# A change to a kernel

A Trainium2 kernel in raw Bass. Each change is traced through the code before it is run; then its result is given, and at the end why.

## The inputs

From the reference program:

~~~python
D_MODEL = 1024
BATCH = 1
SEQ = 256
DEPTH = 1
RW_HEAD_DIM = 64
RW_WIDTH = D_MODEL // 2
RW_HEADS = RW_WIDTH // RW_HEAD_DIM
RW_DECAY_RANK = 64
RW_ICLR_RANK = 64
RW_GATE_RANK = 128
RW_GN_EPS = 64e-5
RET_QK_DIM = 64
RET_QK_WIDTH = D_MODEL // 2
RET_HEADS = RET_QK_WIDTH // RET_QK_DIM
RET_V_DIM = 2 * RET_QK_DIM
RET_V_WIDTH = RET_HEADS * RET_V_DIM
RET_CHUNK = 128
ROPE_BASE = 10000.0
RET_GN_EPS = 1e-5
D_FF = 2816
CONV_WIDTH = 3
RMS_EPS = 1e-6
RW_SIZES = (RW_WIDTH, RW_WIDTH, RW_WIDTH, RW_DECAY_RANK, RW_ICLR_RANK, RW_GATE_RANK)
RET_SIZES = (RET_QK_WIDTH, RET_QK_WIDTH, RET_V_WIDTH, RET_V_WIDTH)
RW_COLS = sum(RW_SIZES)
RET_COLS = sum(RET_SIZES)
IN_SIZES = (RW_COLS, RET_COLS, D_MODEL, D_MODEL)
IN_COLS = sum(IN_SIZES)
DEPTH_2 = 2
N_A_LAYERS = DEPTH_2 // 2
N_B_LAYERS = DEPTH_2 - N_A_LAYERS
SSM_EXPAND = 2
D_INNER = SSM_EXPAND * D_MODEL
SSM_HEAD_DIM = 64
SSM_HEADS = D_INNER // SSM_HEAD_DIM
SSM_GROUPS = 4
SSM_HPG = SSM_HEADS // SSM_GROUPS
def setup_inputs(seed=0):
    out = dict(first_inputs(seed))
    for name, value in second_inputs(seed + 1).items():
        if name != "x":
            out[name + "_2"] = value
    return out
def setup_inputs(seed=0):
    import zlib
    import numpy as np
    out = dict(_drawn_inputs(seed))
    spreads = {}
    factors = {'rw_w2': 8.0,
     'rw_lnx_b': 8.0,
     'ffn_conv_b': 6.115,
     'ssm_conv_b_2': 3.968,
     'kv_norm_w_2': 8.0,
     'k_norm_w_2': 8.0,
     'attn_norm_w_2': 8.0,
     'q_norm_w_2': 8.0,
     'attn_sinks_2': 34.393,
     'ple_norm_w_2': 8.0}
    for name, (base, spread) in spreads.items():
        noise = np.random.default_rng([zlib.crc32(name.encode()), seed]).standard_normal(out[name].shape)
        drawn = base * np.exp(spread * noise) if base else spread * noise
        out[name] = jnp.asarray(drawn.astype(out[name].dtype))
    for name, factor in factors.items():
        out[name] = (out[name] * factor).astype(out[name].dtype)
    return out
~~~

## The kernel

This version passes the check below. Parts that the changes do not touch are left out, as marked.

~~~python
from contextlib import ExitStack
import numpy as np
import concourse.bass as bass
from concourse import mybir
F32 = mybir.dt.float32
F32R = mybir.dt.float32r
I32 = mybir.dt.int32
ALU = mybir.AluOpType
ACT = mybir.ActivationFunctionType
AX = mybir.AxisListType
P = 128
D = 1024
KT = D // P
T = 256
NEG = -1.0e30
# ... lines 16 to 32 left out
    before = np.where(col > row, 0.0, NEG)
# ... lines 34 to 45 left out
RW = (6, 2, 3, 0, 1, 4, 5)
def weight_units():
    out = []
    def turned(name, w, c0, cols, first=0):
        for j in range(first, cols // 256):
            out.append((f"{name}{j}", w, 0, KT, c0 + 256 * j, 256))
    def rows(name, w, c0):
        for half in range(2):
            out.append((f"{name}.{half}", w, 4 * half * P, 4, c0, 512))
# ... lines 55 to 115 left out
def build(nc, io, out, where, ncols):
    ctx = ExitStack()
    with ctx:
# ... lines 119 to 121 left out
        def sem(name):
            if name not in sems:
                sems[name] = ctx.enter_context(nc.semaphore(name))
            return sems[name]
# ... lines 126 to 130 left out
        cols = sb("cols", [P, 512])
# ... lines 132 to 134 left out
        postw = sb("postw", [P, D])
        rowp = sb("rowp", [P, 64 + 64 + 16 + 32 * 3])
        h = sb("h", [P, 2, D])
        xT = (sb("xT_upper", [P, KT, T], F32R), sb("xT_lower", [P, KT, T], F32R))
# ... lines 139 to 158 left out
        def sm(at, *shape):
            n = int(np.prod(shape))
            v = small[:, at:at + n]
            if len(shape) == 2:
                v = v.rearrange("p (a b) -> p a b", a=shape[0])
            if len(shape) == 3:
                v = v.rearrange("p (a b c) -> p a b c", a=shape[0], b=shape[1])
            return v
        def two(at, at2, *shape):
            return ar(at, *shape, of=split_arena), ar(at2, *shape, of=split_arena)
        hs = ar(0, 2, D)
        tmph = hs
# ... lines 171 to 186 left out
        yrwT = two(15376, 12304, 4, T)
        vr, gr = h, ar(2048, 2, D)
        sg = ar(21520, 2, 2, D)
# ... lines 190 to 192 left out
        orow = ar(13328, 2, D)
# ... lines 194 to 200 stand in the diff
        xbc = ar(6144, 24, T)
        cbm = postw[:, :].rearrange("p (a b) -> p a b", a=2)
# ... lines 203 to 213 left out
        xT2 = two(20480, 22528, KT, T)
# ... lines 215 to 223 left out
        ao = ar(21504, 2, D)
        aoT = two(9216, 11264, KT, T)
        ssq, rstd = sm(0, 4), sm(4, 4)
# ... lines 227 to 230 left out
        nacs = sm(136, 2, 32)
        ang, cosd, sind = sm(520, 4, 32), sm(648, 4, 64), sm(904, 4, 64)
# ... lines 233 to 238 stand in the diff
        keep = sm(1308, 14)
# ... lines 240 to 246 left out
        colat, at = {}, 0
# ... lines 248 to 252 left out
        def pc(name, j, r0=0):
            a = colat[(name, r0)] + j
            return cols[:, a:a + 1]
        def pcs(name, n, r0=0):
# ... lines 257 to 284 left out
        def take(pe, key, bank):
            if uses[bank]:
                pe.wait_ge(psum_emptied[bank], uses[bank])
            uses[bank] += 1
            use_of[key] = (bank, uses[bank])
            return PS[bank]
        def fill(ins, key):
            ins.then_inc(psum_full[use_of[key][0]], 1)
        def full(eng, key):
            bank, n = use_of[key]
            eng.wait_ge(psum_full[bank], n)
            return PS[bank]
        def empty(ins, key):
            ins.then_inc(psum_emptied[use_of[key][0]], 1)
        def emptied(eng, *keys):
            for key in keys:
                bank, n = use_of[key]
                eng.wait_ge(psum_emptied[bank], n)
# ... lines 303 to 309 stand in the diff
        block = ctx.enter_context(nc.Block())
        @block.tensor
        def _(pe):
            mm = pe.matmul
            def turns(key, bank, ins):
                ps = take(pe, key, bank)
                for j, a in enumerate(ins):
# ... lines 317 to 324 stand in the diff
                                                               for j in range(4)])
            def mm3(out, a, b, start, stop):
                mm(out, a[0], b[0], start=start, stop=False)
                mm(out, a[0], b[1], start=False, stop=False)
                return mm(out, a[1], b[0], start=False, stop=stop)
            def unit(name):
                n = index[name]
                pe.wait_ge(lowers, n + 1)
                return tiles(part(upper, PARTS, n), n), tiles(part(lower, LOADS, n), n)
            def both(x, *at):
                return x[0][at], x[1][at]
            def used(name, last=None, key=None):
                if key is None:
                    used_count[0] += 1
                    last.then_inc(units_used, 1)
                    unit_done[index[name]] = (units_used, used_count[0])
                else:
                    unit_done[index[name]] = (psum_full[use_of[key][0]], use_of[key][1])
            every = slice(None)
            def turned(name, keys, banks, norm=None):
                w = unit(name)
                for c in range(2):
# ... lines 347 to 374 stand in the diff
                    if ready:
                        ready(2 * half + i + 1)
# ... lines 377 to 381 left out
                used(f"{name}.{half}", *((last,) if half == 0 else (None, keys[1])))
            def rows(name, keys, banks, x, ready=None):
# ... lines 384 to 389 stand in the diff
                pe.wait_ge(sem(f"stage_landed{g}"), 16 * len(STAGES[g]))
# ... lines 391 to 596 left out
            def o_turns(i):
                pe.wait_ge(sem("o_rows"), i + 1)
                for q in range(2):
                    turns(("oT", i, q), 4 + 2 * i + q,
# ... lines 601 to 615 stand in the diff
                    b = 4 * ((j + 1) % 2) + 2 * v
# ... lines 617 to 623 stand in the diff
                for i in range(2):
# ... lines 625 to 679 left out
            def carried(g):
                emptied(pe, ("sst", g))
                ps = take(pe, ("yo", g), 6)
                fill(mm(ps[:, :], xbc[:, 20 + g, P:2 * P], ss0[:, g, :], start=True, stop=True), ("yo", g))
            def group_turns(g, i):
# ... lines 685 to 708 stand in the diff
            turns(("bR",), 5, [xbc[:, 16 + g, 0:P] for g in range(4)])
# ... lines 710 to 732 left out
            for z, (g, n, hf) in enumerate(STEPS):
# ... lines 734 to 745 left out
                if z % 4 == 2:
# ... lines 747 to 764 stand in the diff
                    for i in range(2):
                        ps = take(pe, ("pp", m, f, i), 4 + 2 * f + i)
                        for k in range(2):
                            last = mm3(ps[:, :], both(pT, every, k, slice(i * P, i * P + P)),
# ... lines 769 to 785 stand in the diff
                rows_half(f"ain{j}", half, ps[j], [("ain", j, i) for i in range(2)], xT)
# ... lines 787 to 832 left out
            for z in range(len(UNITS)):
# ... lines 834 to 841 left out
# ... lines 842 to 850 stand in the diff
            xr = io["x"].rearrange("o (i p) d -> p (o i) d", p=P)
            for i in range(2):
                sp.dma_start(h[:, i, :], xr[:, i, :]).then_inc(sem(f"x_landed{i}"), 16)
                if i == 0:
                    sp.dma_start(ident, io["table"][:, 0:P]).then_inc(sem("ident_landed"), 16)
            for n, (name, w, r0, nk, c0, width) in enumerate(units):
                if n == 2:
                    sp.dma_start(consts[:, P:ncols], io["table"][:, P:ncols]).then_inc(sem("consts_landed"), 16)
                w, _, layer = w.partition(":")
                src = io[w][int(layer or 0)] if len(io[w].shape) == 3 else io[w]
                if n >= LOADS:
                    sp.wait_ge(*unit_done[n - LOADS])
# ... lines 863 to 871 stand in the diff
                at = 0
                for name, r0, n in parts:
# ... lines 874 to 882 left out
                    pool.dma_start(stage[at:at + n, g, :], src[r0:r0 + n, :]).then_inc(sem(f"stage_landed{g}"), 16)
# ... lines 884 to 911 left out
            pool.wait_ge(sem("h_ready"), 2)
            spread_row(postw[:, :], io["norm_ffn_post"][0], "postw_landed")
            for m in range(2):
                pool.wait_ge(sem("h_ready" if m else "yz_ready"), 8)
# ... lines 916 to 918 left out
        def _(act):
            chain = [0]
            def link(ins):
                chain[0] += 1
                ins.then_inc(sem("act_chain"), 1)
                act.wait_ge(sem("act_chain"), chain[0])
            A = act.activation
            split_at = [0]
            def split_to(name, more=0):
                while split_at[0] <= min(index[name] + more + PARTS - 2, len(units) - 1):
                    n = split_at[0]
                    act.wait_ge(unit_landed[n % LOADS], 16 * (n // LOADS + 1))
                    part_free(act, n)
                    A(part(upper, PARTS, n), part(loaded, LOADS, n), ACT.Copy).then_inc(uppers, 1)
                    split_at[0] += 1
            def upper_of(dst, key, k0, i, n=4):
# ... lines 935 to 968 stand in the diff
            act.wait_ge(sem("eps_set"), 1)
# ... lines 970 to 975 left out
            def dense(place):
                before, after = quarters[place]
# ... lines 978 to 1078 left out
            def norm_root(count, i, m):
                act.wait_ge(sem("gn_var"), count)
                A(rs8[:, i:m, 0:8], var[:, i:m, 0:8], ACT.Sqrt).then_inc(sem("gn_root"), 1)
# ... lines 1082 to 1087 left out
            A(yrwT[0][:, :, :], yrw[:, :, :], ACT.Copy).then_inc(sem("yrwT_upper"), 1)
# ... lines 1089 to 1094 left out
                    split_to(f"{name}.{r // 4 - 1}", 2)
# ... lines 1096 to 1110 stand in the diff
                    A(actT[0][:, 2 * j + c, :], acc[:, j % 2, c, :], ACT.Copy).then_inc(sem("actT_upper"), 1)
            for j in range(11):
# ... lines 1113 to 1123 left out
                for c in range(2):
# ... lines 1125 to 1135 stand in the diff
            def x_rows(q):
                for i in range(2):
                    copy(xs[:, i, 512 * q:512 * q + 512], ("xsT", i, q))
            for c in range(24):
# ... lines 1140 to 1144 left out
                A(cacc[:, c % 4, :], ps[:, 0:T], ACT.Identity, bias=scb(c), scale=scw(3, c)).then_inc(sem("stap0"), 1)
# ... lines 1146 to 1217 left out
            def embedding_upper(m):
# ... lines 1219 to 1242 stand in the diff
                empty(A(dst, ps[:, :], ACT.Copy), key)
            def head_root(count, m):
                act.wait_ge(sem("hn_in"), count)
                A(rs8[:, :, 0:m], var[:, :, 0:m], ACT.Sqrt).then_inc(sem("hn_root"), 1)
# ... lines 1247 to 1273 left out
            for z in range(len(UNITS)):
# ... lines 1275 to 1293 left out
                if z == 10:
# ... lines 1295 to 1302 stand in the diff
            chain = [0]
            def link(ins):
                chain[0] += 1
                ins.then_inc(sem("ve_chain"), 1)
                ve.wait_ge(sem("ve_chain"), chain[0])
            TT, TS, STT = ve.tensor_tensor, ve.tensor_scalar, ve.scalar_tensor_tensor
            mul, add, sub, mx_ = ALU.mult, ALU.add, ALU.subtract, ALU.max
            def bc(a, *shape):
                return a.broadcast_to(list(shape))
            def four(ps, a=4):
                return ps[:, :].rearrange("p (a b) -> p a b", a=a)
            split_at, xl, lowered = [0], [0], [0]
            def split_to(name, more=0):
                while split_at[0] <= min(index[name] + more + PARTS - 2, len(units) - 1):
                    n = split_at[0]
                    ve.wait_ge(uppers, n + 1)
                    TT(part(lower, LOADS, n), part(loaded, LOADS, n), part(upper, PARTS, n).bitcast(F32), sub) \
                        .then_inc(lowers, 1)
                    split_at[0] += 1
            def lower_of(dst, key, k0, i, n=4):
                lowered[0] += 1
                ve.wait_ge(sem("operand_uppers"), lowered[0])
                ps = full(ve, key)
                c = (slice(None), slice(k0, k0 + n), slice(P * i, P * i + P))
                empty(TT(dst[1][c], four(ps, n), dst[0][c].bitcast(F32), sub), key)
            link(ve.memset(eps6, 1e-6))
            ve.nop().then_inc(sem("eps_set"), 1)
            def columns(g):
                m = sum(p[2] for p in STAGES[g])
# ... lines 1332 to 1389 stand in the diff
            link(TS(om[:, :], pcs("rw_k_a", 4), -1.0, 1.0, mul, add))
            ve.nop().then_inc(sem("keep_ready"), 1)
# ... lines 1392 to 1394 left out
            def dense(place):
                before, after = quarters[place]
# ... lines 1397 to 1652 left out
            TT(yrwT[1][:, :, :], yrw[:, :, :], yrwT[0][:, :, :].bitcast(F32), sub).then_inc(sem("yrwT_ready"), 1)
# ... lines 1654 to 1660 left out
                    emptied(ve, (f"rs{f}", i))
# ... lines 1662 to 1689 stand in the diff
                    TT(actT[1][:, 2 * j + c, :], acc[:, j % 2, c, :], actT[0][:, 2 * j + c, :].bitcast(F32), sub) \
                        .then_inc(sem("act_ready"), 1)
            for j in range(11):
# ... lines 1693 to 1708 left out
                for c in range(2):
                    ve.wait_ge(sem("gelu"), 2 * j + c + 1)
# ... lines 1711 to 1720 stand in the diff
            ve.nop().then_inc(sem("masks_ready"), 1)
# ... lines 1722 to 1730 left out
            def step_logs():
# ... lines 1732 to 1734 left out
                TT(adt[:, :, :], dtv[:, :, :], bc(arow.unsqueeze(1), P, 2, 32), mul).then_inc(sem("adt_ready"), 1)
# ... lines 1736 to 1852 left out
            def embedding_lower(m):
                lowered[0] += 1
                ve.wait_ge(sem("operand_uppers"), lowered[0])
# ... lines 1856 to 1877 stand in the diff
                        emptied(ve, ("pg", m, f, i))
# ... lines 1879 to 1881 left out
                        ve.nop().then_inc(sem("ple_used"), 1)
                        TT(h[:, i, c], h[:, i, c], tmph[:, i, c], add).then_inc(sem("out_ready") if m else sem("ple_joined"), 1)
# ... lines 1884 to 1893 stand in the diff
                    link(ve.tensor_reduce(var[:, i, 0:n], sq[:, i, :, :], AX.X, add))
                TS(var[:, :, 0:n], var[:, :, 0:n], scale / 64, scale * 1e-6, mul, add).then_inc(sem("hn_in"), 1)
            def norm_apply(x, n, w, count):
                ve.wait_ge(sem("hn_root"), count)
# ... lines 1898 to 1965 left out
            for z in range(len(UNITS)):
# ... lines 1967 to 1977 left out
                if z == 10:
# ... lines 1979 to 1987 stand in the diff
# ... lines 1988 to 1999 left out
~~~

## The check

Each version is built for the chip and then run in the instruction-level simulator with its race detector on. The run must end, and the outputs must be finite and agree with the reference within bounds. A version can fail by a data race, a semaphore race, a deadlock, NaN or inf, wrong values, a read of memory that it has not written, or a refusal by the build. The simulator fills memory that was never written with NaN and refuses most reads of bytes that still belong to an earlier tile.

## Change 1, to the kernel above

~~~diff
--- before.py
+++ after.py
@@ -194,7 +194,8 @@
         oT = two(17424, 4096, KT, T)
         ro = lora
         mrow, mT = ar(13328, 2, D), two(9232, 11280, KT, T)
-        mtmp = ar(19472, 512)
+        mtmp = ar(19472, 2, 512)
+        squares = ar(13312, 2, 512)
         actT = two(2048, 7680, 22, T)
         acc = ar(13312, 2, 4, T)
         zrow = ar(2048, 2, 2048)
@@ -233,6 +234,7 @@
         angn = sm(1160, 4, 32)
         posf = sm(1288, 4)
         fcol = sm(1292, 4)
+        halfsq = sm(72, 2)
         om = sm(1296, 4)
         den, dsk = sm(1308, 12, 4), sm(1356, 2, 4)
         eps6 = sm(1364, 1)
@@ -303,7 +305,6 @@
         NORMS = ["norm_mix_pre", "norm_ffn_pre", "ssm_norm_w_2", "ple_norm_w_2", "attn_norm_w_2", "ple_norm_w_2"]
         quarters = quarters_before()
         K_DECAY = -float(np.exp(-0.5))
-        norm_keys = lambda n: [("nT", n, i, q) for i in range(2) for q in range(2)]
         STEPS = [(g, n, hf) for g in range(4) for n in range(2) for hf in range(2)]
         UNITS = [(n, u, o, gh) for u in range(2) for n in range(2) for o in range(2) for gh in range(n + 1)]
         HEADS = [4 if n == 0 else 2 for n, _, _, _ in UNITS]
@@ -317,8 +318,8 @@
                     m, n = a.shape
                     last = pe.transpose(ps[0:n, j * P:j * P + m], a, ident[0:m, 0:m])
                 fill(last, key)
-            def norm_turns(n):
-                for i in range(2):
+            def norm_turns(n, tiles=(0, 1)):
+                for i in tiles:
                     pe.wait_ge(sem("rows_scaled"), 2 * n + i + 1)
                     for q in range(2):
                         turns(("nT", n, i, q), (0 if n in (1, 3, 5) else 4) + 2 * i + q, [hs[:, i, P * (4 * q + j):P * (4 * q + j + 1)]
@@ -347,28 +348,32 @@
                     ps = take(pe, keys[c], banks[c])
                     for k in range(KT):
                         if norm is not None and c == 0 and k % 4 == 0:
-                            xT_ready(norm, 2 + k // 2)
+                            xT_ready(norm, 3 + k // 4)
                         last = mm3(ps[:, 0:T], both(w, every, k, slice(c * P, c * P + P)), both(xT, every, k, every),
                                    k == 0, k == KT - 1)
                     fill(last, keys[c])
                 used(name, key=keys[1])
-            def deep_product(name, n, xt, key, banks, before={}):
-                ps = {(i, f): take(pe, (key, i, f), banks + 2 * i + f) for i in range(2) for f in range(2)}
-                for t in range(n):
-                    if t in before:
-                        before[t]()
-                    if t % 2 == 0:
-                        w = unit(f"{name}{t // 2}")
-                    for i in range(2):
-                        for f in range(2):
-                            last = mm3(ps[i, f][:, :], both(xt, every, t, slice(i * P, i * P + P)),
-                                       both(w, every, t % 2, slice(512 * f, 512 * f + 512)), t == 0, t == n - 1)
-                            if t == n - 1:
-                                fill(last, (key, i, f))
-                    if t == n - 1:
-                        used(f"{name}{t // 2}", key=(key, 1, 1))
-                    elif t % 2:
-                        used(f"{name}{t // 2}", last)
+            def deep_product(name, n, xt, key, banks, before={}, lead=0, tail=0):
+                order = ([(t, i) for i in range(2) for t in range(lead)] +
+                         [(t, i) for t in range(lead, n - tail) for i in range(2)] +
+                         [(t, i) for i in range(2) for t in range(n - tail, n)])
+                ps, ws, left = {}, {}, [4] * (n // 2)
+                for t, i in order:
+                    if (t, i) in before:
+                        before[t, i]()
+                    u = t // 2
+                    if u not in ws:
+                        ws[u] = unit(f"{name}{u}")
+                    for f in range(2):
+                        if t == 0:
+                            ps[i, f] = take(pe, (key, i, f), banks + 2 * i + f)
+                        last = mm3(ps[i, f][:, :], both(xt, every, t, slice(i * P, i * P + P)),
+                                   both(ws[u], every, t % 2, slice(512 * f, 512 * f + 512)), t == 0, t == n - 1)
+                        if t == n - 1:
+                            fill(last, (key, i, f))
+                    left[u] -= 1
+                    if left[u] == 0:
+                        used(f"{name}{u}", *((last,) if u < n // 2 - 1 else (None, (key, 1, 1))))
             def rows_half(name, half, ps, keys, x, ready=None):
                 w = unit(f"{name}.{half}")
                 for i in range(2):
@@ -384,6 +389,23 @@
                 ps = [take(pe, keys[i], banks[i]) for i in range(2)]
                 for half in range(2):
                     rows_half(name, half, ps, keys, x, ready)
+            def rows_by_tile(name, keys, banks, x, ready, between=None):
+                ws = [unit(f"{name}.0"), None]
+                for i in range(2):
+                    ps = take(pe, keys[i], banks[i])
+                    for half in range(2):
+                        if between and half and i == 0:
+                            between()
+                        if ws[half] is None:
+                            ws[half] = unit(f"{name}.{half}")
+                        ready(2 * i + half + 1)
+                        for k in range(4):
+                            last = mm3(ps[:, :], both(x, every, 4 * half + k, slice(i * P, i * P + P)),
+                                       both(ws[half], every, k, every), half + k == 0, half == 1 and k == 3)
+                        if half:
+                            fill(last, keys[i])
+                        if i:
+                            used(f"{name}.{half}", *((last,) if half == 0 else (None, keys[1])))
             def xT_ready(n, pieces):
                 pe.wait_ge(sem("xT_lower_ready"), 4 * n + pieces)
             def column_turns(g):
@@ -601,15 +623,21 @@
                           [orow[:, i, P * (4 * q + j):P * (4 * q + j) + P] for j in range(4)])
             pe.wait_ge(sem("yrwT_ready"), 1)
             o_turns(0)
-            deep_product("brw", 4, yrwT, "brw", 0, {3: lambda: o_turns(1)})
-            emptied(pe, *[("oT", i, q) for i in range(2) for q in range(2)])
-            deep_product("bret", 8, oT, "bret", 4)
-            pe.wait_ge(sem("merged"), 1)
-            for i in range(2):
+            deep_product("brw", 4, yrwT, "brw", 0, {(3, 0): lambda: o_turns(1)})
+            def m_turns(i):
+                pe.wait_ge(sem("merged"), i + 1)
                 for q in range(2):
                     turns(("mT", i, q), 2 * i + q, [mrow[:, i, P * (4 * q + j):P * (4 * q + j) + P] for j in range(4)])
-            emptied(pe, *[("mT", i, q) for i in range(2) for q in range(2)])
-            deep_product("wo", 8, mT, "wo", 4)
+            def turned_half(x, i, q):
+                return lambda: emptied(pe, (x, i, q))
+            deep_product("bret", 8, oT, "bret", 4,
+                         {(0, 0): turned_half("oT", 0, 0), (0, 1): turned_half("oT", 1, 0),
+                          (3, 0): turned_half("oT", 0, 1), (3, 1): turned_half("oT", 1, 1),
+                          (7, 1): lambda: m_turns(0)}, tail=4)
+            deep_product("wo", 8, mT, "wo", 4,
+                         {(0, 0): turned_half("mT", 0, 0), (4, 0): turned_half("mT", 0, 1),
+                          (2, 0): lambda: m_turns(1),
+                          (0, 1): turned_half("mT", 1, 0), (4, 1): turned_half("mT", 1, 1)}, lead=4, tail=4)
             norm_turns(1)
             for j in range(11):
                 for v, name in enumerate("gv"):
@@ -617,7 +645,7 @@
                     turned(f"up{j}{name}", [("up", j, 2 * v), ("up", j, 2 * v + 1)], (b, b + 1),
                            1 if j == v == 0 else None)
             act_tiles = lambda t: lambda: pe.wait_ge(sem("act_ready"), t + 2)
-            deep_product("dn", 22, actT, "dn", 0, {t: act_tiles(t) for t in range(0, 22, 2)})
+            deep_product("dn", 22, actT, "dn", 0, {(t, 0): act_tiles(t) for t in range(0, 22, 2)}, tail=4)
             norm_turns(2)
             def x_turns(q):
                 pe.wait_ge(sem("xbc_ready"), 4 * q + 4)
@@ -685,24 +713,25 @@
                 pe.wait_ge(sem("yg_rows"), 2 * g + i + 1)
                 turns(("gT", g, i), 7, [xs[:, i, 512 * g + P * j:512 * g + P * j + P] for j in range(4)])
             out_banks = {}
-            def out_tile(t):
+            def out_tile(t, tiles=(0, 1)):
                 g = t // 4
                 if t == 0:
                     for i in range(2):
                         for f in range(2):
                             out_banks[i, f] = take(pe, ("so", i, f), 2 * i + f)
                 w = unit(f"so{t // 2}")
-                for i in range(2):
+                for i in tiles:
                     pe.wait_ge(sem("ygT_ready"), 2 * g + i + 1)
                     for f in range(2):
                         last = mm3(out_banks[i, f][:, :], both(ygT[g % 2], every, t % 4, slice(i * P, i * P + P)),
                                    both(w, every, t % 2, slice(512 * f, 512 * f + 512)), t == 0, t == 15)
                         if t == 15:
                             fill(last, ("so", i, f))
-                if t == 15:
-                    used("so7", key=("so", 1, 1))
-                elif t % 2:
-                    used(f"so{t // 2}", last)
+                if 1 in tiles:
+                    if t == 15:
+                        used("so7", key=("so", 1, 1))
+                    elif t % 2:
+                        used(f"so{t // 2}", last)
             z_piece(0, 0, 0)
             z_piece(0, 0, 1)
             pe.wait_ge(sem("xbc_ready"), 24)
@@ -747,18 +776,20 @@
                     carried(g)
             for t in range(8, 12):
                 out_tile(t)
-            for i in range(2):
-                group_turns(3, i)
-            out_tile(12)
+            group_turns(3, 0)
             def embedding_turns(m):
                 pe.wait_ge(sem("p_landed"), 16 * (m + 1))
                 turns(("pT", m), 7, [prow[:, i, P * k:P * k + P] for k in range(2) for i in range(2)])
-            out_tile(13)
-            embedding_turns(0)
-            out_tile(14)
-            out_tile(15)
+            for i in range(2):
+                for t in range(12, 16):
+                    if i and t == 13:
+                        embedding_turns(0)
+                    out_tile(t, (i,))
+                    if i == 0 and t == 12:
+                        group_turns(3, 1)
             def embed(m):
                 n = 3 if m == 0 else 5
+                norm_turns(n, (0,))
                 emptied(pe, ("pT", m))
                 w = unit(f"pp{m}")
                 for f in range(2):
@@ -769,17 +800,17 @@
                                        both(w, every, k, slice(512 * f, 512 * f + 512)), k == 0, k == 1)
                         fill(last, ("pp", m, f, i))
                 used(f"pp{m}", key=("pp", m, 1, 1))
-                norm_turns(n)
+                norm_turns(n, (1,))
                 for f in range(2):
-                    rows(f"pg{m}{f}", [("pg", m, f, i) for i in range(2)], (2 * f, 2 * f + 1), xT,
-                         None if f else lambda pieces: xT_ready(n, pieces))
+                    rows_by_tile(f"pg{m}{f}", [("pg", m, f, i) for i in range(2)], (2 * f, 2 * f + 1), xT,
+                                 lambda pieces: xT_ready(n, pieces))
             embed(0)
-            norm_turns(4)
-            rows("kv", [("kv", i) for i in range(2)], (0, 1), xT2, lambda pieces: pe.wait_ge(sem("xT2_lower_ready"), pieces))
+            norm_turns(4, (0,))
+            rows_by_tile("kv", [("kv", i) for i in range(2)], (0, 1), xT2,
+                         lambda pieces: pe.wait_ge(sem("xT2_lower_ready"), pieces), lambda: norm_turns(4, (1,)))
             AIN = ((2, 3), (0, 1), (2, 3), (2, 3))
-            for j in range(2):
-                rows(f"ain{j}", [("ain", j, i) for i in range(2)], AIN[j], xT,
-                     None if j else lambda pieces: xT_ready(4, pieces))
+            rows_by_tile("ain0", [("ain", 0, i) for i in range(2)], AIN[0], xT, lambda pieces: xT_ready(4, pieces))
+            rows("ain1", [("ain", 1, i) for i in range(2)], AIN[1], xT)
             def ain_half(j, half, ps={}):
                 if half == 0:
                     ps[j] = [take(pe, ("ain", j, i), AIN[j][i]) for i in range(2)]
@@ -842,9 +873,9 @@
                 if z in OUT_TURNS:
                     out_turns(*OUT_TURNS[z])
             out_turns(1, 1, 12, 4)
-            deep_product("ao", 8, aoT, "fo", 0, {0: lambda: emptied(pe, ("aoT", 0, 0), ("aoT", 1, 0)),
-                                                 4: lambda: emptied(pe, ("aoT", 0, 1), ("aoT", 1, 1)),
-                                                 5: lambda: embedding_turns(1)})
+            deep_product("ao", 8, aoT, "fo", 0, {(0, 0): lambda: emptied(pe, ("aoT", 0, 0), ("aoT", 1, 0)),
+                                                 (4, 0): turned_half("aoT", 0, 1), (4, 1): turned_half("aoT", 1, 1),
+                                                 (5, 1): lambda: embedding_turns(1)}, tail=4)
             embed(1)
         @block.sync
         def _(sp):
@@ -863,9 +894,12 @@
                 sp.dma_start(tiles(part(loaded, LOADS, n), n),
                              src[r0:r0 + nk * P, c0:c0 + width].rearrange("(k p) c -> p k c", p=P)) \
                     .then_inc(unit_landed[n % LOADS], 16)
-            sp.wait_ge(sem("out_ready"), 4)
-            sp.dma_start(out.rearrange("o (i p) d -> p (o i) d", p=P), h[:, :, :]).then_inc(sem("out_written"), 16)
-            sp.wait_ge(sem("out_written"), 16)
+            out_rows = out.rearrange("o (i p) d -> p (o i) d", p=P)
+            for z in range(4):
+                c = slice(512 * (z // 2), 512 * (z // 2) + 512)
+                sp.wait_ge(sem("out_ready"), z + 1)
+                sp.dma_start(out_rows[:, z % 2, c], h[:, z % 2, c]).then_inc(sem("out_written"), 16)
+            sp.wait_ge(sem("out_written"), 64)
         @block.gpsimd
         def _(pool):
             for g, parts in enumerate(STAGES):
@@ -935,34 +969,46 @@
                 ps = full(act, key)
                 A(dst[0][:, k0:k0 + n, P * i:P * i + P], ps[:, :].rearrange("p (a b) -> p a b", a=n), ACT.Copy) \
                     .then_inc(sem("operand_uppers"), 1)
-            def norm_upper(n):
-                for x in ((xT2, xT) if n == 4 else (xT,)):
+            def norm_upper(n, x=xT, tiles=(0, 1)):
+                for i in tiles:
                     for q in range(2):
-                        for i in range(2):
-                            xs_count[0] += 1
-                            act.wait_ge(sem("xT_scaled"), xs_count[0])
-                            A(x[0][:, 4 * q:4 * q + 4, P * i:P * i + P],
-                              hs[:, i, 512 * q:512 * q + 512].rearrange("p (a b) -> p a b", a=4), ACT.Copy) \
-                                .then_inc(sem("xT_upper_ready"), 1)
+                        xs_count[0] += 1
+                        act.wait_ge(sem("xT_scaled"), xs_count[0])
+                        A(x[0][:, 4 * q:4 * q + 4, P * i:P * i + P],
+                          hs[:, i, 512 * q:512 * q + 512].rearrange("p (a b) -> p a b", a=4), ACT.Copy) \
+                            .then_inc(sem("xT_upper_ready"), 1)
+            def root_table():
+                A(sm(76, 1), eps6, ACT.Sqrt)
             xs_count = [0]
+            def row_sums(n, i):
+                if n == 0:
+                    act.wait_ge(sem(f"x_landed{i}"), 16)
+                else:
+                    act.wait_ge(sem("h_ready"), 2 * n + i - 1)
+                A(hs[:, i, :], h[:, i, :], ACT.Square, accum_out=ssq[:, i:i + 1]).then_inc(sem("sq_done"), 1)
+                act.wait_ge(sem("sq_done"), 2 * n + i + 1)
+                act.wait_ge(sem("eps_set"), 1)
+                A(rstd[:, i:i + 1], ssq[:, i:i + 1], ACT.Sqrt, scale=1.0 / D, bias=eps6).then_inc(sem("root"), 1)
             def norm(n):
                 for i in range(2):
-                    if n == 0:
-                        act.wait_ge(sem(f"x_landed{i}"), 16)
-                    else:
-                        act.wait_ge(sem("h_ready"), 2 * n + i - 1)
-                    A(hs[:, i, :], h[:, i, :], ACT.Square, accum_out=ssq[:, i:i + 1]).then_inc(sem("sq_done"), 1)
-                    act.wait_ge(sem("sq_done"), 2 * n + i + 1)
-                    act.wait_ge(sem("eps_set"), 1)
-                    A(rstd[:, i:i + 1], ssq[:, i:i + 1], ACT.Sqrt, scale=1.0 / D, bias=eps6).then_inc(sem("root"), 1)
-            def post_norm(key, count):
+                    row_sums(n, i)
+            def post_sums(key, n, i):
+                z = 2 * i
+                ps = full(act, (key, i, 0))
+                A(squares[:, 0, :], ps[:, :], ACT.Square, accum_out=ssq[:, z:z + 1]).then_inc(sem("post_sq"), 1)
+                act.wait_ge(sem("post_sq"), 4 * (n - 1) + z + 1)
+                A(halfsq[:, i:i + 1], ssq[:, z:z + 1], ACT.Identity, scale=1.0 / D, bias=eps6).then_inc(sem("post_half"), 1)
+                ps = full(act, (key, i, 1))
+                A(squares[:, 1, :], ps[:, :], ACT.Square, accum_out=ssq[:, z + 1:z + 2]).then_inc(sem("post_sq"), 1)
+                act.wait_ge(sem("post_half"), 2 * (n - 1) + i + 1)
+                act.wait_ge(sem("post_sq"), 4 * (n - 1) + z + 2)
+                A(rstd[:, 2 + i:3 + i], ssq[:, z + 1:z + 2], ACT.Sqrt, scale=1.0 / D, bias=halfsq[:, i:i + 1]) \
+                    .then_inc(sem("root2"), 1)
+            def post_norm(key, m, n):
+                root_table()
                 for i in range(2):
-                    for f in range(2):
-                        ps = full(act, (key, i, f))
-                        A(hs[:, i, 512 * f:512 * f + 512], ps[:, :], ACT.Square,
-                          accum_out=ssq[:, 2 * i + f:2 * i + f + 1]).then_inc(sem("post_sq"), 1)
-                act.wait_ge(sem("post_sum"), count)
-                A(rstd[:, 0:2], ssq[:, 0:2], ACT.Sqrt, scale=1.0 / D, bias=eps6).then_inc(sem("root2"), 1)
+                    post_sums(key, m, i)
+                    row_sums(n, i)
             def copy(dst, key, w=512, func=ACT.Copy):
                 ps = full(act, key)
                 empty(A(dst, ps[:, 0:w], func), key)
@@ -1096,15 +1142,16 @@
             for i in range(2):
                 for q in range(2):
                     upper_of(oT, ("oT", i, q), 4 * q, i)
-            split_to("bret3", 2)
+            split_to("bret3")
             for i in range(2):
                 for q in range(2):
                     upper_of(mT, ("mT", i, q), 4 * q, i)
-            split_to("wo3", 1)
-            post_norm("wo", 1)
+                if i == 0:
+                    split_to("wo0")
+            split_to("wo3")
+            post_norm("wo", 1, 1)
+            norm_upper(1)
             split_to("wo3", 2)
-            norm(1)
-            norm_upper(1)
             def act_upper(j):
                 for c in range(2):
                     act.wait_ge(sem("act_product"), 2 * j + c + 1)
@@ -1125,11 +1172,10 @@
                     emptied(act, ("up", j, c))
                     A(acc[:, j % 2, c, :], acc[:, j % 2, c, :], ACT.Gelu_apprx_tanh).then_inc(sem("gelu"), 1)
             act_upper(10)
-            split_to("dn10", 1)
-            post_norm("dn", 2)
+            split_to("dn10")
+            post_norm("dn", 2, 2)
+            norm_upper(2)
             split_to("dn10", 2)
-            norm(2)
-            norm_upper(2)
             def z_gate(j):
                 for i in range(2):
                     copy(zrow[:, i, 512 * j:512 * j + 512], ("z", j, i), func=ACT.Silu)
@@ -1219,24 +1265,40 @@
                 ps = full(act, ("pT", m))
                 A(pT[0][:, :, :], ps[:, :].rearrange("p (a b) -> p a b", a=2), ACT.Copy).then_inc(sem("operand_uppers"), 1)
             split_to("so6")
+            split_to("so7")
             embedding_upper(0)
-            split_to("so7", 2)
             def embed(m):
                 n = 3 if m == 0 else 5
-                norm(n)
-                norm_upper(n)
+                before = "so7" if m == 0 else "ao3"
+                root_table()
+                row_sums(n, 0)
+                split_to(before, 1)
+                row_sums(n, 1)
+                norm_upper(n, xT, (0,))
+                split_to(before, 2)
+                norm_upper(n, xT, (1,))
                 for f in range(2):
-                    split_to(f"pg{m}{f}.1", 2 - f)
+                    if f == 0:
+                        split_to(f"pg{m}0.1")
                     for i in range(2):
                         z = 2 * f + i
                         ps = full(act, ("pg", m, f, i))
                         if z >= 2 or m:
                             act.wait_ge(sem("ple_used"), 4 * m + z - 1)
                         empty(A(psg[:, z % 2, :], ps[:, :], ACT.Sigmoid), ("pg", m, f, i))
+                        if f == 0:
+                            split_to(f"pg{m}0.1", 1 + i)
+                        elif m == 0 and i == 0:
+                            root_table()
+                            row_sums(4, 0)
             embed(0)
-            split_to("kv.1")
-            norm(4)
-            norm_upper(4)
+            root_table()
+            split_to("pg01.1", 1)
+            norm_upper(4, xT2, (0,))
+            row_sums(4, 1)
+            norm_upper(4, xT2, (1,))
+            split_to("pg01.1", 2)
+            norm_upper(4, xT)
             def head_rows(dst, sq, key, cols_):
                 ps = full(act, key)
                 A(sq, ps[:, 0:cols_], ACT.Square).then_inc(sem("hn_sq"), 1)
@@ -1295,8 +1357,8 @@
                     upper_of(aoT, ("aoT", 0, 1), 4, 0)
             upper_of(aoT, ("aoT", 1, 1), 4, 1)
             split_to("ao2")
+            split_to("ao3")
             embedding_upper(1)
-            split_to("ao3", 2)
             embed(1)
         @block.vector
         def _(ve):
@@ -1332,58 +1394,56 @@
                 ps = full(ve, ("cols", g))
                 empty(ve.tensor_copy(cols[:, STAGE_AT[g]:STAGE_AT[g] + m], ps[:, 0:m]), ("cols", g))
                 emptied(ve, ("cols", g))
-            def norm(n, name, r0=0):
-                for i in range(2):
-                    ve.wait_ge(sem("root"), 2 * n + i + 1)
-                    link(ve.reciprocal(rstd[:, i:i + 1], rstd[:, i:i + 1]))
-                    TS(hs[:, i, :], h[:, i, :], rstd[:, i:i + 1], None, mul).then_inc(sem("rows_scaled"), 1)
-                if n == 0:
-                    columns(0)
-                for x, w in (((xT2, "kv_norm_w_2"), (xT, name)) if n == 4 else ((xT, name),)):
-                    def scale(p):
-                        q, i = divmod(p, 2)
-                        ps = full(ve, ("nT", n, i, q))
-                        g = cols[:, colat[(w, r0)] + 4 * q:colat[(w, r0)] + 4 * q + 4]
-                        if x is xT and n == 4:
-                            ve.wait_ge(sem("xT2_lower_ready"), p + 1)
-                        TT(four(hs[:, i, 512 * q:512 * q + 512]), four(ps), bc(g.unsqueeze(2), P, 4, P), mul) \
-                            .then_inc(sem("xT_scaled"), 1)
-                    def lower_piece(p):
-                        q, i = divmod(p, 2)
-                        xl[0] += 1
-                        ve.wait_ge(sem("xT_upper_ready"), xl[0])
-                        c = (slice(None), slice(4 * q, 4 * q + 4), slice(P * i, P * i + P))
-                        TT(x[1][c], four(hs[:, i, 512 * q:512 * q + 512]), x[0][c].bitcast(F32), sub) \
-                            .then_inc(sem("xT2_lower_ready" if x is xT2 else "xT_lower_ready"), 1)
-                    scale(0)
-                    scale(1)
-                    if n == 0:
-                        split_to(f"rw{RW[0]}", -1)
-                    for p in range(4):
-                        lower_piece(p)
-                        if p < 2:
-                            scale(p + 2)
-                for i in range(2):
+            def row_scale(n, i):
+                ve.wait_ge(sem("root"), 2 * n + i + 1)
+                link(ve.reciprocal(rstd[:, i:i + 1], rstd[:, i:i + 1]))
+                TS(hs[:, i, :], h[:, i, :], rstd[:, i:i + 1], None, mul).then_inc(sem("rows_scaled"), 1)
+            def scale(n, i, x, w, r0=0):
+                for q in range(2):
+                    ps = full(ve, ("nT", n, i, q))
+                    g = cols[:, colat[(w, r0)] + 4 * q:colat[(w, r0)] + 4 * q + 4]
+                    if x is xT and n == 4:
+                        ve.wait_ge(sem("xT2_lower_ready"), 2 * i + q + 1)
+                    TT(four(hs[:, i, 512 * q:512 * q + 512]), four(ps), bc(g.unsqueeze(2), P, 4, P), mul)                         .then_inc(sem("xT_scaled"), 1)
+            def lower_rows(n, i, x):
+                for q in range(2):
+                    xl[0] += 1
+                    ve.wait_ge(sem("xT_upper_ready"), xl[0])
+                    c = (slice(None), slice(4 * q, 4 * q + 4), slice(P * i, P * i + P))
+                    TT(x[1][c], four(hs[:, i, 512 * q:512 * q + 512]), x[0][c].bitcast(F32), sub)                         .then_inc(sem("xT2_lower_ready" if x is xT2 else "xT_lower_ready"), 1)
+                if x is xT:
                     for q in range(2):
                         empty(ve.nop(), ("nT", n, i, q))
-            def post_norm(key, n):
-                ve.wait_ge(sem("post_sq"), 4 * n)
-                v = ssq[:, :].rearrange("p (a b) -> p a b", a=2)
-                link(TT(rstd[:, 2:4], v[:, :, 0], v[:, :, 1], add))
-                ve.tensor_copy(ssq[:, 0:2], rstd[:, 2:4]).then_inc(sem("post_sum"), 1)
-                ve.wait_ge(sem("root2"), n)
-                link(ve.reciprocal(rstd[:, 0:2], rstd[:, 0:2]))
-                ve.wait_ge(sem("postw_landed"), 16 * n)
+            def post_rows(key, m, i):
+                ve.wait_ge(sem("postw_landed"), 16 * m)
                 ve.wait_ge(sem("x_again"), 16)
-                for i in range(2):
-                    for f in range(2):
-                        c = slice(512 * f, 512 * f + 512)
-                        ps = full(ve, (key, i, f))
-                        empty(STT(out=tmph[:, i, c], in0=ps[:, :], scalar=rstd[:, i:i + 1], in1=postw[:, c],
-                                  op0=mul, op1=mul), (key, i, f))
-                    emptied(ve, (key, i, 0), (key, i, 1))
-                    TT(h[:, i, :], h[:, i, :], tmph[:, i, :], add).then_inc(sem("h_ready"), 1)
-            norm(0, "norm_mix_pre")
+                for f in range(2):
+                    c = slice(512 * f, 512 * f + 512)
+                    ps = full(ve, (key, i, f))
+                    TT(tmph[:, i, c], ps[:, :], postw[:, c], mul).then_inc(sem("post_weighed"), 1)
+                ve.wait_ge(sem("root2"), 2 * (m - 1) + i + 1)
+                link(ve.reciprocal(rstd[:, 2 + i:3 + i], rstd[:, 2 + i:3 + i]))
+                ve.wait_ge(sem("post_weighed"), 4 * (m - 1) + 2 * i + 2)
+                STT(out=h[:, i, :], in0=tmph[:, i, :], scalar=rstd[:, 2 + i:3 + i], in1=h[:, i, :], op0=mul, op1=add)                     .then_inc(sem("h_ready"), 1)
+                for f in range(2):
+                    empty(ve.nop(), (key, i, f))
+            def post_norm(key, m, n, w):
+                post_rows(key, m, 0)
+                row_scale(n, 0)
+                post_rows(key, m, 1)
+                scale(n, 0, xT, w)
+                row_scale(n, 1)
+                lower_rows(n, 0, xT)
+                scale(n, 1, xT, w)
+                lower_rows(n, 1, xT)
+            for i in range(2):
+                row_scale(0, i)
+            columns(0)
+            scale(0, 0, xT, "norm_mix_pre")
+            split_to(f"rw{RW[0]}", -1)
+            lower_rows(0, 0, xT)
+            scale(0, 1, xT, "norm_mix_pre")
+            lower_rows(0, 1, xT)
             split_to(f"rw{RW[1]}")
             columns(1)
             link(TS(keep[:, :], pcs("rw_mu", 14), -1.0, 1.0, mul, add))
@@ -1662,28 +1722,32 @@
             for i in range(2):
                 for q in range(2):
                     lower_of(oT, ("oT", i, q), 4 * q, i)
-            split_to("bret3", 2)
+            split_to("bret0")
             for i in range(2):
                 for f in range(2):
                     c = slice(512 * f, 512 * f + 512)
                     ps = full(ve, ("brw", i, f))
                     empty(TT(mrow[:, i, c], ps[:, :], sg[:, i, 0, c], mul), ("brw", i, f))
             emptied(ve, *[("brw", i, f) for i in range(2) for f in range(2)])
-            for i in range(2):
+            split_to("bret3")
+            def merge(i):
                 for f in range(2):
                     c = slice(512 * f, 512 * f + 512)
                     ps = full(ve, ("bret", i, f))
-                    empty(TT(mtmp, ps[:, :], sg[:, i, 1, c], mul), ("bret", i, f))
-                    emptied(ve, ("bret", i, f))
-                    link(TT(mrow[:, i, c], mrow[:, i, c], mtmp, add))
-            ve.nop().then_inc(sem("merged"), 1)
-            for i in range(2):
-                for q in range(2):
-                    lower_of(mT, ("mT", i, q), 4 * q, i)
-            split_to("wo3", 1)
-            post_norm("wo", 1)
+                    empty(TT(mtmp[:, f, :], ps[:, :], sg[:, i, 1, c], mul), ("bret", i, f))
+                emptied(ve, ("bret", i, 0), ("bret", i, 1))
+                TT(mrow[:, i, :], mrow[:, i, :], mtmp.rearrange("p a b -> p (a b)"), add).then_inc(sem("merged"), 1)
+            merge(0)
+            for q in range(2):
+                lower_of(mT, ("mT", 0, q), 4 * q, 0)
+            ve.wait_ge(sem("merged"), 1)
+            merge(1)
+            split_to("wo0")
+            for q in range(2):
+                lower_of(mT, ("mT", 1, q), 4 * q, 1)
+            split_to("wo3")
+            post_norm("wo", 1, 1, "norm_ffn_pre")
             split_to("wo3", 2)
-            norm(1, "norm_ffn_pre")
             def act_lower(j):
                 for c in range(2):
                     ve.wait_ge(sem("actT_upper"), 2 * j + c + 1)
@@ -1711,10 +1775,9 @@
                     emptied(ve, ("up", j, c + 2))
                     TT(acc[:, b, c, :], acc[:, b, c, :], acc[:, b, 2 + c, :], mul).then_inc(sem("act_product"), 1)
             act_lower(10)
-            split_to("dn10", 1)
-            post_norm("dn", 2)
+            split_to("dn10")
+            post_norm("dn", 2, 2, "ssm_norm_w_2")
             split_to("dn10", 2)
-            norm(2, "ssm_norm_w_2")
             ve.tensor_copy(masks[:, 0, :], ident).then_inc(sem("mask_parts"), 1)
             TS(masks[:, 1, :], const("incl"), 1.0, 2.0 ** 100, sub, mul).then_inc(sem("mask_parts"), 1)
             ve.wait_ge(sem("mask_parts"), 2)
@@ -1856,22 +1919,31 @@
                 ps = full(ve, ("pT", m))
                 empty(TT(pT[1][:, :, :], four(ps, 2), pT[0][:, :, :].bitcast(F32), sub), ("pT", m))
             split_to("so6")
-            embedding_lower(0)
-            split_to("so7", 1)
-            def plain_join(key):
-                for i in range(2):
-                    for f in range(2):
-                        c = slice(512 * f, 512 * f + 512)
-                        ps = full(ve, (key, i, f))
-                        empty(TT(h[:, i, c], h[:, i, c], ps[:, :], add), (key, i, f))
-                    emptied(ve, (key, i, 0), (key, i, 1))
-                    ve.nop().then_inc(sem("h_ready"), 1)
+            split_to("so7")
+            def plain_join(key, i):
+                for f in range(2):
+                    c = slice(512 * f, 512 * f + 512)
+                    ps = full(ve, (key, i, f))
+                    empty(TT(h[:, i, c], h[:, i, c], ps[:, :], add), (key, i, f))
+                emptied(ve, (key, i, 0), (key, i, 1))
+                ve.nop().then_inc(sem("h_ready"), 1)
             def embed(m):
                 n = 3 if m == 0 else 5
-                split_to(f"pg{m}0.0")
-                norm(n, "ple_norm_w_2", 8 * m)
+                key, before = ("so", "so7") if m == 0 else ("fo", "ao3")
+                w = ("ple_norm_w_2", 8 * m)
+                plain_join(key, 0)
+                embedding_lower(m)
+                row_scale(n, 0)
+                plain_join(key, 1)
+                scale(n, 0, xT, *w)
+                row_scale(n, 1)
+                lower_rows(n, 0, xT)
+                split_to(before, 2)
+                scale(n, 1, xT, *w)
+                lower_rows(n, 1, xT)
                 for f in range(2):
-                    split_to(f"pg{m}{f}.1", 2 - f)
+                    if f == 0:
+                        split_to(f"pg{m}0.1")
                     for i in range(2):
                         z = 2 * f + i
                         c = slice(512 * f, 512 * f + 512)
@@ -1884,10 +1956,21 @@
                         if m == 0 and f:
                             ve.wait_ge(sem("ple_joined"), z + 1)
                             ve.nop().then_inc(sem("h_ready"), 1)
-            plain_join("so")
+                        if f == 0:
+                            split_to(f"pg{m}0.1", 1 + i)
+                        elif m == 0 and i == 0:
+                            row_scale(4, 0)
             embed(0)
-            split_to("kv.1")
-            norm(4, "attn_norm_w_2")
+            scale(4, 0, xT2, "kv_norm_w_2")
+            lower_rows(4, 0, xT2)
+            split_to("pg01.1", 1)
+            row_scale(4, 1)
+            scale(4, 1, xT2, "kv_norm_w_2")
+            lower_rows(4, 1, xT2)
+            split_to("pg01.1", 2)
+            for i in range(2):
+                scale(4, i, xT, "attn_norm_w_2")
+                lower_rows(4, i, xT)
             def norm_sums(n, sq, count, scale):
                 ve.wait_ge(sem("hn_sq"), 2 * count)
                 for i in range(2):
@@ -1979,9 +2062,7 @@
                     lower_of(aoT, ("aoT", 0, 1), 4, 0)
             lower_of(aoT, ("aoT", 1, 1), 4, 1)
             split_to("ao2")
-            embedding_lower(1)
-            split_to("ao3", 1)
-            plain_join("fo")
+            split_to("ao3")
             embed(1)
 def kernel(**inputs):
     import concourse.bacc as bacc
~~~

### Trace

1. The hunks in order.
- Arena names: `mtmp` becomes two halves of 512; new `squares = ar(13312, 2, 512)`.
- `halfsq = sm(72, 2)`; `norm_keys` removed.
- `norm_turns` gains `tiles`.
- `turned` waits for `3 + k // 4` pieces; `deep_product` gains `lead` and `tail`, which run row tile 0 ahead of row tile 1.
- `rows_by_tile` added.
- PE: `m_turns(i)` per `merged` count, `bret`, `wo` and `dn` with `tail=4`, `out_tile` by tiles, `embed`, `kv`, `ain0`, `ao`.
- SP: output in four DMAs, `out_written` to 64.
- ACT: `norm_upper` by tile, `root_table`, `row_sums`, `post_sums` (`post_sq`, `post_half`, `root2`, `squares`), `post_norm`, reordered `split_to`, `embed`.
- Vector: `row_scale`, `scale`, `lower_rows`, `post_rows` (`post_weighed`), `post_norm`, `merge`, `plain_join`, `embed`.

2. Arena extents near the new names, in fp32 elements per partition. `mT = two(9232, 11280, KT, T)` has KT*T = 8*256 = 2048: upper 9232 to 11280, lower 11280 to 13328. `mrow = ar(13328, 2, D)` is 13328 to 15376. `mtmp` is 19472 to 20496; `sg` begins at 21520, so the doubled `mtmp` stops 1024 short of it. `squares` is 13312 to 14336. `actT` lower is 7680 + 22*256 = 13312, so `squares` starts exactly at its end. Against `mT`, however, `squares` begins 16 elements before the lower half ends. The names made with `of=split_arena` appear to share one numbering with `arena`: `yrwT` lower is 12304 + 1024 = 13328, where `orow` begins, and `orow` ends at 15376, where `yrwT` upper begins. The definition of `ar` itself is left out.

3. Are `mtmp` and `mrow` ordered in `merge`? `merge(0)` writes `mtmp[:, f, :]`, waits with `emptied` on both banks, then adds with `.then_inc(sem("merged"), 1)`. Before `merge(1)` overwrites `mtmp` stands `ve.wait_ge(sem("merged"), 1)`. PE's `m_turns(i)` waits `merged >= i + 1`. The first products into `mrow` are waited for by `emptied(ve, *[("brw", i, f) ...])`. This part is ordered.

4. PE order for `wo`, n = 8, lead = 4, tail = 4: (0..3, 0), then (0..3, 1), then nothing in the middle since range(4, 4) is empty, then (4..7, 0), then (4..7, 1). Bank for (0, 0) is 4; `fill(last, ("wo", 0, 0))` is issued at (7, 0, f=0). After it come (7, 0, f=1) and all eight products of (4..7, 1), three matmuls each. `m_turns(1)` sits before (2, 0), so all reads of `mrow` precede that fill. The skill's TensorE page says matmuls start and complete in program order, so `mrow` is free when bank 4 fills.

5. Is `mT` lower free by then? At (7, 1) the operand is `both(xt, every, 7, slice(128, 256))`, and `mm3` reads `a[1]` in `mm(out, a[1], b[0], ...)`. That is `mT[1][:, 7, 128:256]`, elements 11280 + 7*256 + 128 = 13200 through 13328. Elements 13312 to 13328 are columns 240 to 255 of that slice, row tile 1 only. They are read twice, for f = 0 and f = 1, as the last work of `wo`.

6. Who writes 13312 to 13328, and when? ACT in `post_norm("wo", 1, 1)`: `root_table()`, then `post_sums("wo", 1, 0)`: `ps = full(act, ("wo", 0, 0))` and `A(squares[:, 0, :], ps[:, :], ACT.Square, ...)`. `squares[:, 0, :]` is 13312 to 13824. The one wait is for the fill at (7, 0, f=0). The matmuls of (7, 1) are later on PE, so the wait proves nothing about them. This is a write by ACT to bytes PE has yet to read.

7. Could an earlier wait on ACT cover it? The instructions before `post_norm` are `upper_of(mT, ...)` and `split_to("wo3")`. The latter handles n up to index("wo3") + PARTS - 2 and calls `part_free(act, n)`, whose body is left out. If it waits for the unit that held the same part, that is n - PARTS, at most index("wo3") - 2 = `wo1`, tiles 2 and 3, completed at (3, 1). It could not be `wo3` without waiting on a bank that fills after (7, 1): `used("wo3")` is keyed to `("wo", 1, 1)`. The call `split_to("wo3", 2)`, which would reach that unit, now comes after `norm_upper(1)`. Nothing printed orders the write after (7, 1). Does PE wait on ACT instead? PE's `before` entries for `wo` are `mT` emptied and `m_turns(1)`, and its weight-unit waits are on `lowers`; none refers to `post_sq`. The pair is unordered in both directions.

8. What about timing? After bank 4's fill, 3 matmuls of (7, 0, f=1) and 24 of (4..7, 1) remain, while one Square over 512 columns starts. The Square would likely finish before the last products, spoiling 16 columns of `mT` lower. For `dn` the same code is harmless on this count: `actT` lower ends at 13312, and `acc` was last used before `dn` could finish, through `act_ready`.

9. Remaining places. `ssq`: `post_sums(…, 0)` uses columns 0 and 1, then `row_sums(n, 0)` rewrites column 0 after `post_half` was waited for; `row_sums(n, 1)` rewrites column 1 after `h_ready`, which follows `root2` through Vector. Closed. `hs`/`tmph`: `row_sums(1, 0)` writes `hs[:, 0, :]` after `h_ready >= 1`, raised by the STT that read it. `row_scale` waits for `root`. Closed.

10. Counts: `turned` waits 4*1 + 3 + 0 = 7, and 8 at k = 4; `lower_rows` raises two per tile in order i then q, so 7 covers both tiles of q = 0. Right. `root2` runs 1..2 then 3..4, matching `2 * (m - 1) + i + 1`. `out_written` is 4*16 = 64, and `out_ready` steps z = 2f + i match `h[:, z % 2, c]`. `halfsq` at 72 and `sm(76, 1)` depend on neighbours left out in lines 227 to 230; no finding rests on them.

11. Weighing. The overlap of `squares` with the last 16 columns of `mT` lower is static, on every schedule, and the tail order leaves the write unordered with the (7, 1) reads. A race detector should report it there, before the spoiled values reach an output comparison. Wrong values would be the second form. The forecast is a data race between ACT's first post-norm Square and PE's last `wo` products.

Verdict before the run: it fails with a data race (chance of passing: 4 in 100).

### Result

The version failed with a data race.

~~~text
PsumBankConflict: PSUM bank conflict (core 0): Activation READ(bank4) and the earlier DVE READ(bank4) both use PSUM bank 4, partitions 0-31, and nothing orders them: the earlier instruction is DVE instruction #293 and engine Activation is only synchronized with DVE instructions through #291.
Prior Instruction I-8645 : DVE TensorTensor wait:S[psum_full4]>=29 out=[dt.float32@arena_set:[[26128, 128], [1, 512]]] in=[dt.float32@bank4_set:[[512, 128], [1, 512]], dt.float32@postw_set:[[1024, 128], [1, 512]]] op=AluOpType.mult  update:S[post_weighed]++1
Current Instruction I-6788 : ACT Activation wait:S[psum_full4]>=29 out=[dt.float32@arena_set+13312:[[26128, 128], [1, 512]], dt.float32@small_set:[[1408, 128], [1, 1]]] in=[dt.float32@bank4_set:[[512, 128], [1, 512]], 0, 1, 0] func=ActivationFunctionType.Square  update:S[post_sq]++1
~~~

## Trying a fix

The message names two reads of PSUM bank 4. DVE's multiply in `post_rows` and ACT's Square in `post_sums` both wait only for `psum_full4` 29, the fill of `("wo", 0, 0)`. Before the change Vector waited for all of `post_sq` before touching these banks; the new `post_rows` dropped that wait. Each multiply must therefore wait for the Square of its own bank: count `4 * (m - 1) + 2 * i + f + 1`, in the order in which `post_sums` raises it. That covers `dn` too and keeps the halves separate. Steps 5 to 7 found another fault behind the same Square: `squares` starts at 13312, while `mT` lower ends at 13328 and is still being read. Starting it at 13328 puts it at 13328 to 14352, exactly `mrow[:, 0, :]`, whose transposes ACT has already waited for.

~~~diff
--- before.py
+++ after.py
@@ -196,5 +196,5 @@
         mrow, mT = ar(13328, 2, D), two(9232, 11280, KT, T)
         mtmp = ar(19472, 2, 512)
-        squares = ar(13312, 2, 512)
+        squares = ar(13328, 2, 512)
         actT = two(2048, 7680, 22, T)
         acc = ar(13312, 2, 4, T)
@@ -1421,4 +1421,5 @@
                     c = slice(512 * f, 512 * f + 512)
                     ps = full(ve, (key, i, f))
+                    ve.wait_ge(sem("post_sq"), 4 * (m - 1) + 2 * i + f + 1)
                     TT(tmph[:, i, c], ps[:, :], postw[:, c], mul).then_inc(sem("post_weighed"), 1)
                 ve.wait_ge(sem("root2"), 2 * (m - 1) + i + 1)
~~~

Each Square now completes before Vector reads its bank, for `wo` and `dn` alike. No cycle arises: the second tile's Squares wait for `h_ready` of the first tile, which needs only the first two `post_sq` counts of that norm. For `dn`, the moved `squares` lies inside `acc`, whose uses precede the fill through `act_ready`. The remaining risk is a left-out name near 14352, or another fault in the many reordered stages that the first one hid. Chance of passing: 72 in 100.

The patched version passed the check.

The run confirms that the two hunks together pass; the patched version was not run on a chip. The wait cures the reported fault for `wo` and `dn`, giving up only the overlap of Vector's multiply with ACT's Square on the same bank. The move of `squares` takes it off the `mT` bytes that PE may still read, but no run tested either hunk alone, so that second fault is not proven.

## Why change 1 failed

The deciding rule is on the Trainium skill's PSUM page: a ScalarE read against a VectorE read of one bank and quadrant raises `PSUM_COLLISION`, mostly with wrong data. A run on a chip would be harmed if the two reads overlap; not run. Before the change, `ve.wait_ge(sem("post_sq"), 4 * n)` stood ahead of Vector's `STT`, so every Square of the norm came first.

The trace in hindsight. The outcome was reached by a wrong cause. Step 6 decided it, following ACT's Square into `squares`; no step looked at Vector's read of the same bank.

Step 11 is false: "a data race between ACT's first post-norm Square and PE's last `wo` products". The reported pair is that Square and Vector's `TT`.

The overlap of steps 5 to 7 recounts: 16 elements shared, with 27 matmuls after the one that fills bank 4. It is likely a real fault, but no run reported it. The patched version lacks it, since `squares` now starts where `mT` lower ends. Step 2's shared numbering and step 7's `part_free` rest on left-out lines. The result does not settle these.

To carry over. When a change lets a second engine start on a quadrant of a PSUM bank at the same fill that releases the first engine there, look for a wait between the two engines even if both only read, and check which removed wait used to hold the second one back.
